# A change to a kernel

A Trainium2 kernel in Tile. Each change is traced through the code before it is run; then its result is given, and at the end why.

## The inputs

From the reference program:

~~~python
D_MODEL = 1024
BATCH = 1
SEQ = 256
DEPTH = 2
N_RET_HEADS = 4
RET_QK_DIM = D_MODEL // N_RET_HEADS
RET_V_DIM = 2 * RET_QK_DIM
RET_QK_TOTAL = N_RET_HEADS * RET_QK_DIM
RET_V_TOTAL = N_RET_HEADS * RET_V_DIM
RET_IN_WIDTH = 2 * RET_QK_TOTAL + 2 * RET_V_TOTAL
RET_CHUNK = 128
ROPE_BASE = 10000.0
POOL_WINDOWS = (2, 4, 8, 16)
POOL_GROUPS = len(POOL_WINDOWS)
POOL_GROUP_WIDTH = D_MODEL // POOL_GROUPS
D_FF = ((8 * D_MODEL // 3 + 255) // 256) * 256
N_EXPERTS = 8
TOP_K = 2
D_FF_EXPERT = 7 * D_MODEL // 2
MOE_BLOCK = 256
N_MOD = 6
EPS = 1e-6
N_A = (DEPTH + 1) // 2
N_B = DEPTH // 2
kernel_name = 'hybrid_retention_pool_moe_adaln'
_drawn_inputs = setup_inputs
def setup_inputs(seed: int = 0) -> dict:
    key = jax.random.key(seed)
    ks = jax.random.split(key, 24)
    f32 = jnp.float32
    nrm = lambda k, shape, s: jax.random.normal(k, shape, f32) * s
    D = D_MODEL
    return {
        'x': nrm(ks[0], (BATCH, SEQ, D), 1.0),
        'c': nrm(ks[1], (BATCH, D), 1.0),
        'ada_w': nrm(ks[2], (DEPTH, D, N_MOD * D), 0.5 * D ** -0.5),
        'ada_b': nrm(ks[3], (DEPTH, N_MOD * D), 0.01),
        'norm_gain': 1.0 + nrm(ks[4], (DEPTH, 2, D), 0.05),
        'ret_w_in': nrm(ks[5], (N_A, D, RET_IN_WIDTH), D ** -0.5),
        'ret_gn_gain': 1.0 + nrm(ks[6], (N_A, RET_V_TOTAL), 0.05),
        'ret_w_out': nrm(ks[7], (N_A, RET_V_TOTAL, D), RET_V_TOTAL ** -0.5),
        'ffn_w_gate': nrm(ks[8], (N_A, D, D_FF), D ** -0.5),
        'ffn_w_up': nrm(ks[9], (N_A, D, D_FF), D ** -0.5),
        'ffn_w_down': nrm(ks[10], (N_A, D_FF, D), D_FF ** -0.5),
        'pool_w': nrm(ks[11], (N_B, POOL_GROUPS, POOL_GROUP_WIDTH, POOL_GROUP_WIDTH), POOL_GROUP_WIDTH ** -0.5),
        'pool_b': nrm(ks[12], (N_B, POOL_GROUPS, POOL_GROUP_WIDTH), 0.01),
        'pool_scale': 1.0 + nrm(ks[13], (N_B, D), 0.1),
        'moe_router': nrm(ks[14], (N_B, D, N_EXPERTS), D ** -0.5),
        'moe_w_gate': nrm(ks[15], (N_B, N_EXPERTS, D, D_FF_EXPERT), D ** -0.5),
        'moe_w_up': nrm(ks[16], (N_B, N_EXPERTS, D, D_FF_EXPERT), D ** -0.5),
        'moe_w_down': nrm(ks[17], (N_B, N_EXPERTS, D_FF_EXPERT, D), D_FF_EXPERT ** -0.5),
        'final_norm_gain': 1.0 + nrm(ks[18], (D,), 0.05),
    }
def setup_inputs(seed=0):
    import zlib
    import numpy as np
    out = dict(_drawn_inputs(seed))
    spreads = {}
    factors = {'ada_b': 3.062, 'ret_gn_gain': 5.315, 'pool_b': 23.048, 'pool_scale': 2.676}
    for name, (base, spread) in spreads.items():
        noise = np.random.default_rng([zlib.crc32(name.encode()), seed]).standard_normal(out[name].shape)
        drawn = base * np.exp(spread * noise) if base else spread * noise
        out[name] = __import__('jax').numpy.asarray(drawn.astype(out[name].dtype))
    for name, factor in factors.items():
        out[name] = (out[name] * factor).astype(out[name].dtype)
    return out
~~~

## The kernel

This version passes the check below. Parts that the changes do not touch are left out, as marked.

~~~python
import math
from collections import deque
from contextlib import ExitStack, contextmanager, nullcontext
import concourse.bass as bass
import concourse.tile as tile
from concourse import mybir
from concourse.bass import ds
from concourse._compat import with_exitstack
F = mybir.dt.float32
R = mybir.dt.float32r
I32 = mybir.dt.int32
AF = mybir.ActivationFunctionType
# ... lines 13 to 15 left out
SP = mybir.EngineType.SP
P = 128
D = 1024
KD = D // P
T = 256
TB = T // P
EPS = 1e-6
NH = 4
DV = 512
DFF = 2816
NFB = DFF // 256
NE = 8
DFE = 3584
NJ = DFE // 512
WINDOWS = (2, 4, 8, 16)
C_GAIN, C_ADAB, C_PB, C_PS, C_FG, C_GN, C_RT = 0, 32, 128, 136, 144, 152, 168
N_COLS = C_RT + 64
K_ID, K_TRI, K_IOTA, K_LOW, K_DM = 0, 128, 256, 384, 448
K_CS = K_DM + NH * 384
K_BAND = K_CS + 2 * TB * P
N_CONST = K_BAND + 4 * 384
W_FIRST = (8, 4, 0, 2)
W_REST = (5, 9, 1, 3, 6, 10, 7, 11)
N_RAW, N_SPL, N_E8, N_OHT = 6, 3, 4, 4
HALF = P // 2
N_WIDE = 3
WIDE = tuple(0 < p <= N_WIDE for p in range(NE))
_wide = iter([(p, j) for p in range(1, N_WIDE + 1) for j in range(NJ)])
# ... lines 44 to 51 stand in the diff
    nc = tc.nc
    cst = ctx.enter_context(tc.tile_pool(name="cst", bufs=1))
    act = ctx.enter_context(tc.tile_pool(name="act", bufs=1))
    sm = ctx.enter_context(tc.tile_pool(name="sm", bufs=3))
    psA = ctx.enter_context(tc.tile_pool(name="psA", bufs=6, space=PSUM))
    psT = ctx.enter_context(tc.tile_pool(name="psT", bufs=2, space=PSUM))
    def bank():
        return psA.tile([P, 512], F, tag="a", name="bank")
    def tbank():
        return psT.tile([P, 512], F, tag="t", name="tbank")
    def buf(tag, shape, bufs=1, dt=F, name=None):
        return act.tile([P] + shape, dt, tag=tag, name=name or tag, bufs=bufs)
    def w2(shape, name, dt=F):
        return buf("w2", shape, 4, dt, name)
    c1 = act.tile([1, D], F, tag="g_row", name="c1", bufs=1)
    nc.sync.dma_start(c1, c_row)
    xs = cst.tile([P, TB, D], F, name="xs")
    for b in range(TB):
        nc.sync.dma_start(xs[:, b], x[b * P:(b + 1) * P, :])
    kp = cst.tile([P, K_DM], F, name="kp")
    ident = kp[:, K_ID:K_ID + P]
    col = cst.tile([P, N_COLS], F, name="col")
    nc.sync.dma_start(ident, const[:, K_ID:K_ID + P])
    ada_first = act.tile([P, 2048], F, tag="raw", name="raw", bufs=N_RAW)
    nc.sync.dma_start(ada_first, ada_0[0])
    nc.sync.dma_start(col, cols)
# ... lines 78 to 81 left out
    nc.vector.tensor_add(fold, ident[:, 0:HALF], ident[:, HALF:P])
    cb = buf("cb", [2048])[:, :D]
    silu_c = nc.scalar.activation(c1, c1, AF.Silu)
    for h in range(2):
        ps = tbank()
        nc.tensor.matmul(ps, one[0:1].to_broadcast([1, P]), c1[:, 512 * h:512 * (h + 1)], start=True, stop=True)
        nc.vector.tensor_copy(cb[:, 512 * h:512 * (h + 1)], ps)
    def split(hi, lo, src):
        return nc.scalar.activation(hi, src, AF.Copy), nc.vector.tensor_sub(lo, src, hi.bitcast(F))
    @contextmanager
    def behind(*instructions):
        with ExitStack() as s:
            for i in instructions:
# ... lines 95 to 100 stand in the diff
            ring.append((tag, bufs, uses - 1))
        t = buf(tag, [2048], bufs, name="raw")
        n = 1024 if in_halves else 2048
        for c in range(0, 2048, n):
            nc.sync.dma_start(t[:, c:c + n], src[:, c:c + n])
        return t
    def weights(src, step=2048, held=((), (), (), ()), in_halves=False):
# ... lines 108 to 115 stand in the diff
                    splits.append(split(hi[:, strip], lo[:, strip], t[:, strip]))
            parts.append((hi, lo))
        def at(c, n=512):
            hi, lo = parts[c // 2048]
            return hi[:, c % 2048:c % 2048 + n], lo[:, c % 2048:c % 2048 + n]
        at.splits = splits
        return at
    def mm3(ps, xh, xl, wh, wl, start, stop):
        nc.tensor.matmul(ps, xh, wh, start=start, stop=False)
        nc.tensor.matmul(ps, xh, wl, start=False, stop=False)
        nc.tensor.matmul(ps, xl, wh, start=False, stop=stop)
    mod = cst.tile([P, 96], F, name="mod")
    def ada_sums(src, ms, w=None):
        if w is None:
            w = load(src)
        for s, m in zip((w[:, :D], w[:, D:]), ms):
            nc.vector.scalar_tensor_tensor(s, s, 1.0, cb, op0=ALU.mult, op1=ALU.mult, accum_out=mod[:, m:m + 1])
    ada_done = 0
    def ada_next(n):
        nonlocal ada_done
        for _ in range(n):
            if ada_done < 40:
# ... lines 138 to 140 left out
                if m % 8 == 6:
                    s = slice(m - 6, m + 2)
                    nc.vector.tensor_add(mod[:, s], mod[:, s], col[:, C_ADAB + m - 6:C_ADAB + m + 2])
    def mcol(l, m):
        return mod[:, 48 * l + 8 * m:48 * l + 8 * m + 8]
    def row_to(ps, cols4):
        for i in range(4):
            nc.tensor.transpose(ps[:, i * P:(i + 1) * P], cols4[:, i:i + 1].to_broadcast([P, P]), ident)
    def row(r, cols8, bank_of=None):
        for h in range(0, KD, 4):
            ps = (bank_of or tbank)()
            row_to(ps, cols8[:, h:h + 4])
            nc.scalar.activation(r[:, h * P:(h + 4) * P], ps, AF.Copy)
        return r
    def gain_of(l, i):
        c = C_GAIN + (2 * l + i) * KD
        return col[:, c:c + KD]
    def acol(l, s, gain):
        a = cst.tile([P, KD], F, name=f"acol{l}{s}")
        nc.vector.scalar_tensor_tensor(a, mcol(l, s + 1), 1.0, gain, op0=ALU.add, op1=ALU.mult)
        return a
    def rstd_of(ss, scale, n=1):
        v = sm.tile([P, n], F, tag="var", name="var")
        nc.vector.tensor_scalar(v, ss, scale, EPS, op0=ALU.mult, op1=ALU.add)
        s = sm.tile([P, n], F, tag="sd", name="sd")
        root = nc.scalar.activation(s, v, AF.Sqrt)
# ... lines 167 to 169 left out
    def norm_scale(b, junk):
        ss = sm.tile([P, 2], F, tag="ss", name="ss")
        v = sm.tile([P, 1], F, tag="var", name="var")
        for n in range(2):
            c = slice(512 * n, 512 * (n + 1))
            nc.scalar.activation(junk(n), xs[:, b, c], AF.Square, scale=D ** -0.5, accum_out=ss[:, n:n + 1])
            if n == 0:
                nc.vector.tensor_scalar(v, ss[:, 0:1], EPS, None, op0=ALU.add)
        s = sm.tile([P, 1], F, tag="sd", name="sd")
        root = nc.scalar.activation(s, ss[:, 1:2], AF.Sqrt, bias=v)
# ... lines 180 to 182 left out
    def table(func, after):
        t = sm.tile([P, 1], F, tag="tab", name="tab")
        nc.scalar.activation(t, after, func, scale=0.0)
    def normed(xn, b):
        rs, root = norm_scale(b, lambda n: xn[:, b, 512 * n:512 * (n + 1)])
        return root, nc.vector.tensor_scalar_mul(xn[:, b], xs[:, b], rs), rs
    def hT_parts():
        return buf("T_h", [KD, T], dt=R), buf("T_l", [KD, T], dt=R)
    def mod_f(vector, out, ps, a, s, k):
        if vector:
            nc.vector.tensor_scalar(out, ps, a[:, k:k + 1], s[:, k:k + 1], op0=ALU.mult, op1=ALU.add)
        else:
            nc.scalar.activation(out, ps, AF.Identity, scale=a[:, k:k + 1], bias=s[:, k:k + 1])
    def mod_T(hi, lo, ps, a, s, k, vector=False):
        t = w2([ps.shape[1]], "hT_f")
        mod_f(vector, t, ps, a, s, k)
        return split(hi, lo, t)
    def transpose4(src):
        ps = tbank()
        for i in range(4):
            nc.tensor.transpose(ps[:, i * P:(i + 1) * P], src[:, i * P:(i + 1) * P], ident)
        return ps
    def tok(b):
        return slice(b * P, (b + 1) * P)
    with behind(silu_c):
        table(AF.Sqrt, one)
    xn = buf("a8", [TB, D], 2, name="xn")
# ... lines 210 to 213 left out
    xT = buf("e8", [KD, T], N_E8, name="xT")
    for b in range(TB):
        for g in range(0, KD, 4):
            ps = transpose4(xn[:, b, g * P:(g + 4) * P])
            nc.scalar.activation(xT[:, g:g + 4, tok(b)], ps.rearrange("p (c t) -> p c t", c=4), AF.Copy)
    scale1 = cst.tile([P, KD], F, name="scale1")
    nc.vector.tensor_scalar(scale1, col[:, C_ADAB + 8:C_ADAB + 16], 1.0, None, op0=ALU.add)
    first = [[tbank() for _ in range(TB)]] + [[bank() for _ in range(TB)] for _ in range(3)]
    for k in range(KD):
        ada_sums(ada_0[k], (k, 8 + k), None if k else ada_first)
        nc.scalar.activation(mod[:, k:k + 1], mod[:, k:k + 1], AF.Identity, bias=col[:, C_ADAB + k:C_ADAB + k + 1])
        nc.vector.scalar_tensor_tensor(a1[:, k:k + 1], mod[:, 8 + k:9 + k], scale1[:, k:k + 1], gain_of(0, 0)[:, k:k + 1],
                                       op0=ALU.add, op1=ALU.mult)
        h_k = mod_T(hh[:, k], hl[:, k], xT[:, k], a1, mod, k)
        at = weights(w_0[k], 1024, held=((), h_k))
        for f in range(4):
            wh, wl = at(512 * f)
            for b in range(TB):
                mm3(first[f][b], hh[:, k, tok(b)], hl[:, k, tok(b)], wh, wl, k == 0, k == KD - 1)
    kd = buf("kd", [K_BAND - K_DM])
    nc.sync.dma_start(kd, const[:, K_DM:K_BAND])
    nc.sync.dma_start(kp[:, P:K_DM], const[:, P:K_DM])
    def rotary(pss):
        for b in range(TB):
            c0 = K_CS - K_DM + 2 * P * b
            cs = kd[:, c0:c0 + 2 * P].rearrange("p (s o d) -> p s o d", s=2, o=1)
            psv = pss[b].rearrange("p (a d) -> p a d", d=P)
            pc = w2([2, 2, P], "rot_c")
            qs = w2([2, 2, P], "rot_s")
            for d, i in ((pc, 0), (qs, 1)):
                nc.vector.tensor_mul(d.rearrange("p h s d -> p (h s) d"), psv, cs[:, i].to_broadcast([P, 4, P]))
            o = w2([2, 2, P], "rot_o")
# ... lines 246 to 248 left out
            yield b, ps.rearrange("p (c t) -> p c t", c=4)
    def win_done(f, pss, st):
        if f < 4:
            if f < 2:
                st["qk"] = buf("qk", [2, 4, T])
            d = st["qk"][:, f // 2]
            for b, ps in rotary(pss):
                nc.scalar.activation(d[:, :, tok(b)], ps, AF.Copy)
        else:
            h = f % 4
            if f"vy{h}" not in st:
                st[f"vy{h}"] = buf("a8", [2, TB, DV], 2)
            for b in range(TB):
                if f < 8:
                    nc.scalar.activation(st[f"vy{h}"][:, 0, b], pss[b], AF.Copy)
                else:
                    nc.scalar.activation(st[f"vy{h}"][:, 1, b], pss[b], AF.Silu)
    def scores(h, st):
        ps = tbank()
        i0 = 2 * (h % 2)
        q, k = st["qk"][:, 0], st["qk"][:, 1]
        for i in (i0, i0 + 1):
            nc.tensor.matmul(ps[:, 0:256], k[:, i, 0:P], q[:, i, :], start=(i == i0), stop=(i > i0))
        for i in (i0, i0 + 1):
            nc.tensor.matmul(ps[:, 256:384], k[:, i, P:T], q[:, i, P:T], start=(i == i0), stop=(i > i0))
        s = st[f"s{h}"] = buf("dT", [384], 2, name="sT")
        nc.vector.tensor_mul(s, ps[:, 0:384], kd[:, 384 * h:384 * (h + 1)])
    def attend(h, st):
# ... lines 277 to 290 left out
        rs, _ = rstd_of(mv[:, :, 1], 1.0, TB)
        for b in range(TB):
            nc.scalar.activation(y[:, b], y[:, b], AF.Copy, scale=rs[:, b:b + 1])
            ps = transpose4(y[:, b])
            for i in range(4):
                gain = col[:, C_GN + 4 * h + i:C_GN + 4 * h + i + 1]
                p1, hi = ps[:, i * P:(i + 1) * P], yT[:, 0, i, tok(b)]
# ... lines 298 to 305 left out
    st = {}
# ... lines 307 to 310 left out
    after = {0: [(attend, 0)], 2: [(attend, 1)], 4: [(scores, 2), (scores, 3)], 6: [(attend, 2)], 7: [(attend, 3)]}
    for i, f in enumerate(W_REST):
        at = weights(w_in[i])
# ... lines 314 to 324 left out
    for h in range(NH):
        yT = st[f"yT{h}"]
        at = weights(w_out[h])
        last = h == NH - 1
        steps = [(i, b) for i in range(4) for b in range(TB)]
        if last:
            steps = [(i, b) for b in range(TB) for i in range(4)]
# ... lines 332 to 342 left out
    for b in range(TB):
        root, scaled, _ = normed(xn, b)
# ... lines 345 to 349 left out
        else:
            with behind(root):
                table(AF.Silu, xs[:, b, 0:1])
        for g in range(0, KD, 4):
            ps = transpose4(xn[:, b, g * P:(g + 4) * P])
            for i in range(4):
                k = g + i
                h_done = mod_T(hh[:, k, tok(b)], hl[:, k, tok(b)], ps[:, i * P:(i + 1) * P], a, mcol(0, 3), k, i % 2)
    acc = [[bank() for _ in range(2)] for _ in range(TB)]
    def ffn_T(hd):
        ps = tbank().rearrange("p (c t) -> p c t", c=2)
        for b in range(TB):
            for c in range(2):
                nc.tensor.transpose(ps[:, c, tok(b)], hd[:, b, c * P:(c + 1) * P], ident)
        th = buf("dT", [2, 2, T], 2, R, name="dT")
        split(th[:, 0], th[:, 1], ps)
        return th
    def gu_block(j, hd_before):
        at = weights(f_gu[j], **{} if j else dict(step=1024, held=(early, early, late, late)))
        hd = w2([TB, 256], "ffn_h")
        pss = [bank() for _ in range(TB)]
        th = None
        steps = [(b, k) for b in range(TB) for k in range(KD)] if j == 0 else [(b, k) for k in range(KD) for b in range(TB)]
        for i, (b, k) in enumerate(steps):
            if i == 8 and j:
                th = ffn_T(hd_before)
            wh, wl = at(512 * k)
            mm3(pss[b], hh[:, k, tok(b)], hl[:, k, tok(b)], wh, wl, k == 0, k == KD - 1)
        for b in range(TB):
            sg = w2([256], "sg")
            nc.scalar.activation(sg, pss[b][:, 0:256], AF.Silu)
            nc.vector.tensor_mul(hd[:, b], pss[b][:, 256:512], sg)
        return hd, th
    def down_weights(j):
        return weights(f_dn[:, 2048 * j:2048 * (j + 1)])
    def down_block(j, at, th, c, b):
        for n in range(2):
            wh, wl = at(1024 * c + 512 * n)
            mm3(acc[b][n], th[:, 0, c, tok(b)], th[:, 1, c, tok(b)], wh, wl, j == 0 and c == 0, j == NFB - 1 and c == 1)
    hd = None
    for j in range(NFB):
        hd, th = gu_block(j, hd)
        if 0 < j < NFB - 1:
            at = down_weights(j - 1)
            for c in range(2):
                for b in range(TB):
                    down_block(j - 1, at, th, c, b)
        with behind(*h_done):
            ada_next(ADA_F[j])
        if j == 7:
            g_row = row(buf("g_row", [D]), mcol(0, 5))
            gs = cst.tile([P, KD], F, name="gs")
            nc.vector.tensor_mul(gs, mcol(1, 2), col[:, C_PS:C_PS + KD])
            gsb = cst.tile([P, KD], F, name="gsb")
            nc.vector.tensor_mul(gsb, gs, col[:, C_PB:C_PB + KD])
            r = buf("qk", [2, D], name="pool_rows")
            gs_row, gsb_row = row(r[:, 0], gs), row(r[:, 1], gsb)
            a_p, s_p = acol(1, 0, gain_of(1, 0)), mcol(1, 0)
        if j == 9:
            assert ada_done == 40
            a_m, s_m = acol(1, 3, gain_of(1, 1)), mcol(1, 3)
            rt0 = col[:, C_RT:C_RT + NE * KD].rearrange("p (k e) -> p k e", e=NE)
            rt = cst.tile([P, KD, NE], F, name="rt")
            nc.vector.tensor_mul(rt, rt0, a_m.rearrange("p (k o) -> p k o", o=1).to_broadcast([P, KD, NE]))
            ps = tbank()
# ... lines 415 to 419 left out
    table(AF.Sqrt, hd[:, 1, 0:1])
    last = [(NFB - 2, down_weights(NFB - 2), th)]
    kb = buf("cb", [2048], name="kb")[:, :N_CONST - K_BAND]
    nc.sync.dma_start(kb, const[:, K_BAND:N_CONST])
    wp = load(pool_w)
# ... lines 425 to 428 left out
    last.append((NFB - 1, down_weights(NFB - 1), ffn_T(hd)))
    for b in range(TB):
        for j, at, th in last:
            for c in range(2):
                down_block(j, at, th, c, b)
    xn = buf("T_l", [TB, D], name="xn_p")
    hT = buf("a8", [TB, KD, P], 2, name="hT_p")
    hw = buf("kd", [TB, D], name="hw")
    for b in range(TB):
# ... lines 438 to 440 left out
        nc.vector.tensor_add(xs[:, b], xs[:, b], gsb_row)
    ring.append(ring.popleft())
    r = buf("raw", [2, D], N_RAW, name="m_rows")
    am_row, sm_row = row(r[:, 0], a_m, bank), row(r[:, 1], s_m, bank)
    xm = buf("T_h", [TB, D], name="xm")
    xT = []
    def turn_xs(b):
        xT.append(buf("dT", [KD, P], 2, name="xT_r"))
        for g in range(0, KD, 4):
            ps = transpose4(xs[:, b, g * P:(g + 4) * P])
# ... lines 451 to 453 left out
            else:
                nc.scalar.activation(d, ps.rearrange("p (c t) -> p c t", c=4), AF.Copy)
    def band(ps, n, rows, src, start, stop):
        for i in range(2):
            g = 2 * n + i
            nc.tensor.matmul(ps[:, 256 * i:256 * (i + 1)], kb[:, 384 * g:384 * (g + 1)][:, rows],
                             src[:, 256 * g:256 * (g + 1)], start=(start and i == 0), stop=(stop and i == 1))
    for b in range(TB):
        pooled = [bank() for _ in range(2)]
# ... lines 463 to 466 left out
        if b:
            for n in range(2):
                band(pooled[n], n, slice(2 * P, 3 * P), hw[:, 0], True, False)
            turn_xs(0)
        for n in range(2):
            ps = bank()
# ... lines 473 to 477 left out
            nc.scalar.activation(hw[:, b, 512 * n:512 * (n + 1)], ps, AF.Copy)
        for n in range(2):
            band(pooled[n], n, slice(b * P, (b + 1) * P), hw[:, b], b == 0, True)
            c = slice(512 * n, 512 * (n + 1))
            nc.vector.tensor_add(xs[:, b, c], xs[:, b, c], pooled[n])
            nc.vector.tensor_mul(xm[:, b, c], xs[:, b, c], am_row[:, c])
    lg = cst.tile([P, TB, NE], F, name="lg")
    turn_xs(1)
    for b in range(TB):
        rs, root = norm_scale(b, lambda n: w2([512], "junk"))
        ps = tbank()
        for k in range(KD):
            nc.tensor.matmul(ps[:, 0:NE], xT[b][:, k], rt[:, k], start=(k == 0), stop=(k == KD - 1))
        nc.vector.scalar_tensor_tensor(lg[:, b], ps[:, 0:NE], rs, lg0, op0=ALU.mult, op1=ALU.add)
        if b == 0:
            for c in (slice(0, 512), slice(512, 1024)):
                nc.vector.scalar_tensor_tensor(xm[:, b, c], xm[:, b, c], rs, sm_row[:, c], op0=ALU.mult, op1=ALU.add)
# ... lines 495 to 498 left out
    above = buf("oh", [TB, NE, 2, NE], name="above")
    gt, eq = above[:, :, :, 0], above[:, :, :, 1]
    low = kp[:, K_LOW:K_LOW + 64].rearrange("p (o e j) -> p o e j", o=1, e=NE).to_broadcast([P, TB, NE, NE])
    nc.vector.tensor_tensor(eq, lg_j, lg_e, op=ALU.is_equal)
    nc.vector.tensor_tensor(gt, lg_j, lg_e, op=ALU.is_gt)
    nc.vector.tensor_mul(eq, eq, low)
    sel = small([TB, NE], "sel")
    nc.vector.tensor_reduce(sel, above.rearrange("p b e i j -> p b e (i j)"), axis=AX.X, op=ALU.add)
# ... lines 507 to 538 stand in the diff
    nc.tensor.matmul(ps[:, 8:16], tri, sel[:, 1], start=True, stop=False)
    nc.tensor.matmul(ps[:, 8:16], ones, sel[:, 0], start=False, stop=True)
    slot = small([TB, NE], "slot")
    nc.vector.tensor_copy(slot, ps[:, 0:16].rearrange("p (b e) -> p b e", b=TB))
    iota = kp[:, K_IOTA:K_IOTA + P]
    def gating():
        mx = small([TB], "mx")
        nc.vector.tensor_reduce(mx, lg, axis=AX.X, op=ALU.max)
        gate = small([TB, NE], "gate")
        bc = lambda a: a.rearrange("p (b o) -> p b o", o=1).to_broadcast([P, TB, NE])
        nc.vector.tensor_sub(gate, lg, bc(mx))
        nc.scalar.activation(gate, gate, AF.Exp)
        nc.vector.tensor_mul(gate, gate, sel)
        den = small([TB], "den")
        nc.vector.tensor_reduce(den, gate, axis=AX.X, op=ALU.add)
# ... lines 554 to 565 stand in the diff
        tmp = buf("oh", [4 * N * N], name="tmp")
        over = tmp[:, 0:2 * N * N].rearrange("p (e i j) -> p e i j", e=N, i=2)
        nc.vector.tensor_tensor(over[:, :, 1], cj, ce, op=ALU.is_equal)
        nc.vector.tensor_tensor(over[:, :, 0], cj, ce, op=ALU.is_gt)
        lower = kp[:, K_LOW:K_LOW + 64].rearrange("p (e j) -> p e j", e=NE)[:, 1:, 1:]
# ... lines 571 to 576 stand in the diff
        part = tmp[:, 3 * N * N:].rearrange("p (r e) -> p r e", r=N)
        def take(a, out):
            nc.vector.tensor_mul(part, at, a.rearrange("p (o e) -> p o e", o=1).to_broadcast([P, N, N]))
            nc.vector.tensor_reduce(out, part, axis=AX.X, op=ALU.add)
        place = small([N], "place")
# ... lines 582 to 593 stand in the diff
        nc.vector.tensor_scalar(room[:, 1:], room[:, 1:], float(HALF), None, op0=ALU.add)
        more = small([NE], "more")
        nc.vector.tensor_sub(more, cnt, room)
        most = small([1], "most")
        nc.vector.tensor_reduce(most, more, axis=AX.X, op=ALU.max)
# ... lines 599 to 605 stand in the diff
            if narrow:
                nc.vector.tensor_scalar(oh[:, b].rearrange("p (o s) -> p o s", o=2),
                                        iota[:, 0:HALF].rearrange("p (o s) -> p o s", o=1).to_broadcast([P, 2, HALF]),
                                        slots[b], sels[b], op0=ALU.is_equal, op1=ALU.mult)
            else:
# ... lines 611 to 640 stand in the diff
    def up(at, xe, narrow=False):
        ps = bank()
        for k in range(KD):
            wh, wl = at(512 * k)
            if narrow:
                mm2(ps, xe[:, k], wh, wl, k == 0, k == KD - 1)
# ... lines 647 to 655 stand in the diff
    def moe_T(hd):
# ... lines 657 to 663 stand in the diff
        return t
    def fold_T(gu):
        ps = tbank().rearrange("p (g c t) -> p g c t", g=2, c=4)
        for i, a in enumerate(gu):
            for c in range(4):
                nc.tensor.matmul(ps[:, i, c], a[:, c * P:(c + 1) * P], fold, start=True, stop=True)
        sg = w2([4, HALF], "sg_n")
# ... lines 671 to 679 stand in the diff
                wh, wl = at(1024 * c + 512 * n)
                if narrow:
# ... lines 682 to 705 stand in the diff
    ready = {0: prepare(xe_of(0), pick(slot, 0), pick(sel, 0), True)}
# ... lines 707 to 782 stand in the diff
            rs, _ = norm_scale(b, lambda n: o[:, 512 * n:512 * (n + 1)])
            for c in (slice(0, 512), slice(512, 1024)):
                nc.vector.scalar_tensor_tensor(o[:, c], xs[:, b, c], rs, f_row[:, c], op0=ALU.mult, op1=ALU.mult)
                nc.sync.dma_start(out[b * P:(b + 1) * P, c], o[:, c])
    finish()
    most = nc.values_load(most_i[0:1, 0:1], min_val=0, max_val=T,
                          skip_runtime_bounds_check_because="a count of 256 tokens at most")
    with tc.If(most > 0):
        slot2 = cst.tile([P, TB, NE], F, name="slot2")
        nc.vector.tensor_sub(slot2, slot, room.rearrange("p (o e) -> p o e", o=1).to_broadcast([P, TB, NE]))
        with tc.For_i(0, NE, 1) as e:
            se = sm.tile([P, TB, 1], F, tag="slot_e", name="slot_e")
            nc.vector.tensor_copy(se, slot2[:, :, ds(e, 1)])
            ge = sm.tile([P, TB, 1], F, tag="gate_e", name="gate_e")
            nc.vector.tensor_copy(ge, gate[:, :, ds(e, 1)])
            sl = sm.tile([P, TB, 1], F, tag="sel_e", name="sel_e")
            nc.vector.tensor_copy(sl, sel[:, :, ds(e, 1)])
            xe, ohT, steps = prepare(buf("a8", [2, KD, P], 2, R, name="xe"), [se[:, b] for b in range(TB)],
                                     [sl[:, b] for b in range(TB)])
            for step in steps:
                step()
# ... lines 804 to 812 stand in the diff
    import numpy as np
    f32 = np.float32
    k = np.zeros((P, N_CONST), f32)
    k[:, K_ID:K_ID + P] = np.eye(P)
    k[:, K_TRI:K_TRI + P] = np.triu(np.ones((P, P)), 1)
    k[:, K_IOTA:K_IOTA + P] = np.arange(P)
    k[:, K_LOW:K_LOW + 64] = np.tril(np.ones((NE, NE)), -1).reshape(1, 64)
    t = np.arange(T)
    for g, w in enumerate(WINDOWS):
        m = ((t[None, :] >= t[:, None]) & (t[None, :] - t[:, None] < w)) / np.minimum(t + 1, w)[None, :].astype(np.float64)
        m = m - np.eye(T)
# ... lines 824 to 834 left out
    half = 128
    inv = f32(10000.0) ** (-np.arange(half, dtype=f32) / f32(half))
# ... lines 837 to 842 left out
def _layout(i):
    import numpy as np
    A = {n: np.asarray(a) for n, a in i.items()}
    def cols(a):
        return np.ascontiguousarray(a.reshape(-1, P).T)
# ... lines 848 to 850 left out
    r = {"x": A["x"].reshape(T, D)}
# ... lines 852 to 854 left out
    r["c_row"] = A["c"].reshape(1, D)
    r["const"] = _constants()
    w = A["ada_w"].transpose(0, 2, 1).reshape(96, P, D)
    r["ada_0"] = w[:16].reshape(2, KD, P, D).transpose(1, 2, 0, 3).reshape(KD, P, 2048)
    r["ada"] = w[16:].reshape(40, 2, P, D).transpose(0, 2, 1, 3).reshape(40, P, 2048)
# ... lines 860 to 862 left out
    r["w_out"] = A["ret_w_out"][0].reshape(4, 4, P, D).transpose(0, 2, 1, 3).reshape(4, P, 4096)
    r["f_gu"] = np.concatenate([tiles(A[n][0], 256) for n in ("ffn_w_gate", "ffn_w_up")], 3).reshape(NFB, P, 4096)
    r["f_dn"] = A["ffn_w_down"][0].reshape(22, P, D).transpose(1, 0, 2).reshape(P, 22 * D)
    r["pool_w"] = A["pool_w"][0].reshape(4, 2, P, 256).transpose(2, 0, 1, 3).reshape(P, 2048)
    for n, s in (("m_g", "moe_w_gate"), ("m_u", "moe_w_up")):
        r[n] = A[s][0].reshape(NE, KD, P, NJ, 512).transpose(0, 3, 2, 1, 4).reshape(NE * NJ * P, 4096)
    r["m_d"] = A["moe_w_down"][0].reshape(NE, NJ, 4, P, D).transpose(0, 1, 3, 2, 4).reshape(NE * NJ * P, 4096)
    return {n: np.ascontiguousarray(a) for n, a in r.items()}
def kernel(**inputs):
# ... lines 872 to 875 left out
    for name, a in _layout(inputs).items():
        arrays[f"in_{name}_dram"] = a
        args.append(nc.dram_tensor(f"in_{name}_dram", a.shape, mybir.dt.from_np(a.dtype), kind="ExternalInput").ap())
    args.append(nc.dram_tensor("out_0_dram", (T, D), F, kind="ExternalOutput").ap())
# ... lines 880 to 882 left out
    return r.results[0]["out_0_dram"].reshape(1, T, D)
~~~

## The check

Each version is built for the chip and then run in the instruction-level simulator with its race detector on. The run must end, and the outputs must be finite and agree with the reference within bounds. A version can fail by a data race, a semaphore race, a deadlock, NaN or inf, wrong values, a read of memory that it has not written, or a refusal by the build. The simulator fills memory that was never written with NaN and refuses most reads of bytes that still belong to an earlier tile. Tile gives a tile its slot at its first write; tiles of one tag take their slots in the order in which the code first writes them, while other ready work may be reordered; a deadlock over slots is found when the kernel is built.

## Change 1, to the kernel above

~~~diff
--- before.py
+++ after.py
@@ -44,8 +44,11 @@
 _narrow = iter([(p, j) for p in range(N_WIDE + 1, NE) for j in range(NJ)])
 BLOCKS = [(0, j) for j in range(NJ)] + [next(_wide if t % 7 in (0, 2, 4) else _narrow) for t in range(7 * NJ)]
 assert len(set(BLOCKS)) == NE * NJ and BLOCKS[-1] == (NE - 1, NJ - 1)
+PROGRAM = [("d", BLOCKS[i - 2]) if what == "d" else (what, BLOCKS[i]) for i in range(NE * NJ + 2) for what in "gud"
+           if (i > 1 if what == "d" else i < NE * NJ)]
+AHEAD = 4
 ALWAYS = math.inf
-SPARE = ((8, "a8", 2, 2), (11, "kd", 1, 3), (12, "qk", 1, 10), (12, "cb", 1, ALWAYS), (9, "T_l", 1, ALWAYS))
+SPARE = ((8, "a8", 2, 2), (11, "kd", 1, 3))
 ADA_B, ADA_O, ADA_F = (1, 1, 1, 1, 1, 1, 1, 1), (3, 3, 0, 0), (0, 0, 4, 4, 3, 3, 3, 3, 3, 3, 0)
 @with_exitstack
 def trunk(ctx, tc, x, cols, c_row, const, ada_0, ada, w_0, w_in, w_out, f_gu, f_dn, pool_w, m_g, m_u, m_d, out):
@@ -95,6 +98,11 @@
                 s.enter_context(tc.issue_after(i.ins))
             yield
     ring = deque([("raw", N_RAW, ALWAYS)] * N_RAW)
+    halves = deque([("w_hi", "w_lo", N_SPL)] * N_SPL)
+    def halves_of():
+        tag_hi, tag_lo, bufs = halves[0]
+        halves.rotate(-1)
+        return buf(tag_hi, [2048], bufs, R, name="w_hi"), buf(tag_lo, [2048], bufs, R, name="w_lo")
     def load(src, in_halves=False):
         tag, bufs, uses = ring.popleft()
         if uses > 1:
@@ -108,8 +116,7 @@
         parts, splits = [], []
         for h in range(0, src.shape[1], 2048):
             t = load(src[:, h:h + 2048], in_halves)
-            hi = buf("w_hi", [2048], N_SPL, R)
-            lo = buf("w_lo", [2048], N_SPL, R)
+            hi, lo = halves_of()
             for c in range(0, 2048, step):
                 strip = slice(c, c + step)
                 with behind(*held[len(splits)]):
@@ -507,32 +514,36 @@
     chosen = nc.vector.tensor_scalar(sel, sel, 2.0, None, op0=ALU.is_lt)
     for c in (slice(0, 512), slice(512, 1024)):
         nc.vector.scalar_tensor_tensor(xm[:, 1, c], xm[:, 1, c], rs, sm_row[:, c], op0=ALU.mult, op1=ALU.add)
-    n_blocks = NE * NJ
     expert = [0] + [None] * (NE - 1)
     def sources():
-        def rows(a, i):
-            p, j = BLOCKS[i]
-            if p == 0:
-                return a[j * P:(j + 1) * P, :]
-            if expert[p] is None:
-                expert[p] = nc.values_load(place_i[0:1, p - 1:p], engines=[SP], min_val=1, max_val=NE - 1,
+        for what, (p, j) in PROGRAM:
+            a = dict(g=m_g, u=m_u, d=m_d)[what]
+            if p and expert[p] is None:
+                expert[p] = nc.values_load(known[0][0:1, p - 1:p], engines=[SP], min_val=1, max_val=NE - 1,
                                            skip_runtime_bounds_check_because="a permutation of 1 to 7")
-            return a[ds((expert[p] * NJ + j) * P, P), :]
-        for i in range(n_blocks + 2):
-            if i < n_blocks:
-                yield rows(m_g, i)
-                yield rows(m_u, i)
-            if i > 1:
-                yield rows(m_d, i - 2)
-    srcs = sources()
+            rows = a[ds((expert[p] * NJ + j) * P, P), :] if p else a[j * P:(j + 1) * P, :]
+            for h in range(2):
+                yield rows[:, 2048 * h:2048 * (h + 1)]
+    halves.append(("cb", "T_l", 1))
     once = [ring[i][:2] + (1,) for i in range(2)]
     ring.rotate(-2)
     for place, *spare in SPARE:
         ring.insert(place, tuple(spare))
     ring.extendleft(reversed(once))
-    ps = tbank()
-    for _ in range(2):
-        nc.tensor.matmul(ps, ident, xs[:, 1, 0:512], start=True, stop=True)
+    feed, stream = sources(), deque()
+    def fetch(step=2048):
+        src = next(feed, None)
+        if src is not None:
+            t, (hi, lo) = load(src), halves_of()
+            for c in range(0, 2048, step):
+                split(hi[:, c:c + step], lo[:, c:c + step], t[:, c:c + step])
+            stream.append((hi, lo))
+    def next_weights():
+        pair = [stream.popleft() for _ in range(2)]
+        def at(c, n=512):
+            hi, lo = pair[c // 2048]
+            return hi[:, c % 2048:c % 2048 + n], lo[:, c % 2048:c % 2048 + n]
+        return at
     ps = tbank()
     tri = kp[:, K_TRI:K_TRI + P]
     nc.tensor.matmul(ps[:, 0:8], tri, sel[:, 0], start=True, stop=True)
@@ -554,12 +565,13 @@
         nc.vector.reciprocal(den, den)
         nc.vector.tensor_mul(gate, gate, bc(den))
         return gate, row(buf("g_row", [D], name="g2_row"), mcol(1, 5))
-    def ordering():
+    def ordering(known):
         N = NE - 1
         ps = tbank()
         for b in range(TB):
             nc.tensor.matmul(ps[:, 0:NE], ones, sel[:, b], start=(b == 0), stop=(b == TB - 1))
         cnt = small([NE], "cnt")
+        yield
         nc.vector.tensor_copy(cnt, ps[:, 0:NE])
         cj = cnt[:, 1:].rearrange("p (o j) -> p o j", o=1).to_broadcast([P, N, N])
         ce = cnt[:, 1:].rearrange("p (e o) -> p e o", o=1).to_broadcast([P, N, N])
@@ -571,6 +583,7 @@
         nc.vector.tensor_mul(over[:, :, 1], over[:, :, 1], lower)
         rank = small([N], "rank")
         nc.vector.tensor_reduce(rank, over.rearrange("p e i j -> p e (i j)"), axis=AX.X, op=ALU.add)
+        yield
         at = tmp[:, 2 * N * N:3 * N * N].rearrange("p (r e) -> p r e", r=N)
         nc.vector.tensor_tensor(at, rank.rearrange("p (o e) -> p o e", o=1).to_broadcast([P, N, N]),
                                 iota[:, 0:N].rearrange("p (r o) -> p r o", o=1).to_broadcast([P, N, N]), op=ALU.is_equal)
@@ -582,12 +595,14 @@
         take(iota[:, 1:NE], place)
         place_i = cst.tile([P, N], I32, name="place_i")
         nc.vector.tensor_copy(place_i, place)
+        yield
         placed = []
         for name, a in (("slot", slot), ("sel", sel), ("gate", gate)):
             t = small([TB, N], name + "_p")
             for b in range(TB):
                 take(a[:, b, 1:], t[:, b])
             placed.append(t)
+            yield
         room = small([NE], "room")
         nc.vector.memset(room[:, 0:1], float(HALF))
         nc.vector.tensor_scalar(room[:, 1:], rank, float(N_WIDE), float(HALF), op0=ALU.is_lt, op1=ALU.mult)
@@ -599,7 +614,7 @@
         nc.vector.tensor_scalar(most, most, 0.0, None, op0=ALU.max)
         most_i = cst.tile([P, 1], I32, name="most_i")
         nc.vector.tensor_copy(most_i, most)
-        return place_i, placed, room, most_i
+        known.extend([place_i, placed, room, most_i])
     def one_hot(slots, sels, narrow):
         oh = buf("oh", [TB, P])
         for b in range(TB):
@@ -611,30 +626,33 @@
                 nc.vector.tensor_scalar(oh[:, b], iota, slots[b], sels[b], op0=ALU.is_equal, op1=ALU.mult)
         return oh
     def prepare(xe, slots, sels, narrow=False):
-        oh = None
         ohT = buf("ohT", [T], N_OHT, R)
         ns = HALF if narrow else P
+        st = {}
+        def hot():
+            st["oh"] = one_hot(slots, sels, narrow)
         def gather(n):
-            nonlocal oh
-            if n == 0:
-                oh = one_hot(slots, sels, narrow)
-            ps = tbank()[:, 0:4 * ns]
+            oh = st["oh"]
+            ps = st[n] = tbank()[:, 0:4 * ns]
             for i in range(4):
                 c = slice(P * (4 * n + i), P * (4 * n + i + 1))
                 for b in range(TB):
                     nc.tensor.matmul(ps[:, i * ns:(i + 1) * ns], xm[:, b, c], oh[:, b, 0:ns], start=(b == 0), stop=(b == TB - 1))
-            ps = ps.rearrange("p (c t) -> p c t", c=4)
+        def parts(n):
+            ps = st.pop(n).rearrange("p (c t) -> p c t", c=4)
             k = slice(4 * n, 4 * (n + 1))
             if narrow:
                 split(xe[:, k, 0], xe[:, k, 1], ps)
             else:
                 split(xe[:, 0, k], xe[:, 1, k], ps)
         def back():
-            ps = tbank()
+            oh = st.pop("oh")
+            ps = st["back"] = tbank()
             for b in range(TB):
                 nc.tensor.transpose(ps[:, tok(b)], oh[:, b], ident)
-            nc.scalar.activation(ohT, ps[:, 0:T], AF.Copy)
-        return xe, ohT, [lambda n=n: gather(n) for n in range(2)] + [back]
+        def back_out():
+            nc.scalar.activation(ohT, st.pop("back")[:, 0:T], AF.Copy)
+        return xe, ohT, [hot, lambda: gather(0), lambda: parts(0), lambda: gather(1), lambda: (parts(1), back()), back_out]
     def mm2(ps, x, wh, wl, start, stop):
         nc.tensor.matmul(ps, x, wh, start=start, stop=False)
         nc.tensor.matmul(ps, x, wl, start=False, stop=stop)
@@ -647,9 +665,11 @@
             else:
                 mm3(ps, xe[:, 0, k], xe[:, 1, k], wh, wl, k == 0, k == KD - 1)
         return ps
-    def hidden(pg, pu):
+    def silu(pg):
         sg = w2([512], "sg")
         nc.scalar.activation(sg, pg, AF.Silu)
+        return sg
+    def hidden(sg, pu):
         hd = w2([512], "moe_h")
         nc.vector.tensor_mul(hd, pu, sg)
         return hd
@@ -657,7 +677,7 @@
         ps = transpose4(hd)
         th = buf("dT", [2, 4, P], 2, R, name="dT")
         split(th[:, 0], th[:, 1], ps.rearrange("p (c t) -> p c t", c=4))
-        return th
+        yield th
     def take_out(ps, name):
         t = w2([512], name)
         nc.scalar.activation(t, ps, AF.Copy)
@@ -671,9 +691,10 @@
         nc.scalar.activation(sg, ps[:, 0], AF.Silu)
         hd = w2([4, HALF], "h_n")
         nc.vector.tensor_mul(hd, ps[:, 1], sg)
+        yield None
         th = buf("dT", [4, 2, HALF], 2, R, name="dT")
         split(th[:, :, 0], th[:, :, 1], hd)
-        return th
+        yield th
     def down(at, th, ye, first, last, narrow=False):
         for c in range(4):
             for n in range(2):
@@ -682,24 +703,40 @@
                     mm2(ye[n], th[:, c], wh, wl, first and c == 0, last and c == 3)
                 else:
                     mm3(ye[n], th[:, 0, c], th[:, 1, c], wh, wl, first and c == 0, last and c == 3)
-    def combine(ye, ohT, gates, g2_row, last=False):
-        yp = buf("kd", [1 if last else 2, D], dt=F if last else R, name="yp")
-        def take(n):
-            c = slice(512 * n, 512 * (n + 1))
-            t = yp[:, 0, c] if last else w2([512], "y_g")
-            nc.vector.tensor_mul(t, ye[n], g2_row[:, c])
-            if not last:
-                split(yp[:, 0, c], yp[:, 1, c], t)
+    def combine(ye, ohT, gates, g2_row, y_g, last=False):
+        st = {}
+        half = lambda n: slice(512 * n, 512 * (n + 1))
+        def scaled():
+            to = y_g
+            if last:
+                st["yp"] = buf("kd", [1, D], name="yp")
+                to = st["yp"][:, 0]
+            for n in range(2):
+                nc.vector.tensor_mul(to[:, half(n)], ye[n], g2_row[:, half(n)])
+        def upper():
+            st["yp"] = buf("kd", [2, D], dt=R, name="yp")
+            for n in range(2):
+                nc.scalar.activation(st["yp"][:, 0, half(n)], y_g[:, half(n)], AF.Copy)
+        def lower():
+            yp = st["yp"]
+            for n in range(2):
+                nc.vector.tensor_sub(yp[:, 1, half(n)], y_g[:, half(n)], yp[:, 0, half(n)].bitcast(F))
         def give(n, b):
-            c = slice(512 * n, 512 * (n + 1))
-            ps = tbank()
+            ps, yp = tbank(), st["yp"]
+            st["ps"] = ps
             if last:
-                nc.tensor.matmul(ps, ohT[:, tok(b)].bitcast(F), yp[:, 0, c], start=True, stop=True)
+                nc.tensor.matmul(ps, ohT[:, tok(b)].bitcast(F), yp[:, 0, half(n)], start=True, stop=True)
             else:
-                nc.tensor.matmul(ps, ohT[:, tok(b)], yp[:, 0, c], start=True, stop=False)
-                nc.tensor.matmul(ps, ohT[:, tok(b)], yp[:, 1, c], start=False, stop=True)
-            nc.vector.scalar_tensor_tensor(xs[:, b, c], ps, gates[b], xs[:, b, c], op0=ALU.mult, op1=ALU.add)
-        return [lambda: (take(0), take(1))] + [lambda n=n, b=b: give(n, b) for n in range(2) for b in range(TB)]
+                for i in range(2):
+                    nc.tensor.matmul(ps, ohT[:, tok(b)], yp[:, i, half(n)], start=(i == 0), stop=(i == 1))
+        def add(n, b):
+            c = half(n)
+            nc.vector.scalar_tensor_tensor(xs[:, b, c], st.pop("ps"), gates[b], xs[:, b, c], op0=ALU.mult, op1=ALU.add)
+        steps = [scaled] if last else [scaled, upper, lower]
+        for n in range(2):
+            for b in range(TB):
+                steps += [lambda n=n, b=b: give(n, b), lambda n=n, b=b: add(n, b)]
+        return steps
     pick = lambda a, e: [a[:, b, e:e + 1] for b in range(TB)]
     xe_n = buf("a8", [2, KD, 2, HALF], 2, R, name="xe_n")
     xe_of = lambda p: buf("a8", [2, KD, P], 2, R, name="xe") if WIDE[p] else xe_n[:, (p > 0) * (p + 1) % 2]
@@ -707,76 +744,84 @@
     for run in ready[0][2]:
         run()
     with behind(root, chosen):
-        coming = weights(next(srcs), 1024)
-    def behind_next():
-        return behind(*coming.splits[len(coming.splits) // 2]) if coming else nullcontext()
-    def advance():
-        nonlocal coming
-        at, src = coming, next(srcs, None)
-        coming = None if src is None else weights(src)
-        return at
+        for _ in range(2):
+            fetch(1024)
     steps, first_steps = [], []
     def step():
         if first_steps or steps:
             (first_steps or steps).pop(0)()
-    def turned_of(i, parts):
-        return moe_T(parts) if WIDE[BLOCKS[i][0]] else fold_T(parts)
     def picked(a, placed, p):
         return pick(a, 0) if p == 0 else pick(placed, p - 1)
-    outs, ths = {}, {}
-    def down_of(i):
-        p, j = BLOCKS[i]
-        if j == 0:
-            outs[p] = [bank(), bank()]
-        down(advance(), ths.pop(i), outs[p], j == 0, j == NJ - 1, not WIDE[p])
-        if j == NJ - 1 and p < NE - 1:
-            while steps:
-                steps.pop(0)()
-            steps.extend(combine(outs[p], ready[p][1], picked(gate, gate_p, p), g2_row))
-            steps.pop(0)()
+    y_gs = buf("qk", [2, D], name="y_g")
+    gates, mid, ths, outs, known = {}, {}, {}, {}, []
+    turning = None
+    def finish_combine(p):
+        steps.extend(combine(outs[p], ready[p][1], picked(gate, known[1][2], p), g2_row, y_gs[:, len(outs) % 2], p == NE - 1))
     def prepare_next(p):
+        slot_p, sel_p, _ = known[1]
         ready[p] = prepare(xe_of(p), pick(slot_p, p - 1), pick(sel_p, p - 1), not WIDE[p])
         first_steps.extend(ready[p][2])
-    mid = None
-    for i, (p, j) in enumerate(BLOCKS):
-        wide = WIDE[p]
-        pg = up(advance(), ready[p][0], not wide)
-        with behind_next():
-            if not wide:
-                g_out = take_out(pg, "g_out")
-            if i:
-                ths[i - 1] = turned_of(i - 1, mid)
+    def turn(block=None):
+        nonlocal turning
+        if block is not None:
+            turning = block, (moe_T if WIDE[block[0]] else fold_T)(mid.pop(block))
+        if turning is not None:
+            th = next(turning[1])
+            if th is not None:
+                ths[turning[0]] = th
+                turning = None
+    with tc.manual_schedule():
+        while len(stream) < AHEAD:
+            fetch()
+        for n, (what, block) in enumerate(PROGRAM):
+            p, j = block
+            wide = WIDE[p]
+            if what == "d":
+                if j == 0:
+                    outs[p] = [bank(), bank()]
+                if block == BLOCKS[-1]:
+                    turn(block)
+                    while block not in ths:
+                        turn()
+                down(next_weights(), ths.pop(block), outs[p], j == 0, j == NJ - 1, not wide)
+                fetch()
+                if j == NJ - 1:
+                    while p == NE - 1 and (first_steps or steps):
+                        step()
+                    finish_combine(p)
+                    if p < NE - 1:
+                        steps.pop(-11)()
+            else:
+                if what == "g":
+                    while first_steps and first_steps[0] in ready[p][2]:
+                        step()
+                ps = up(next_weights(), ready[p][0], not wide)
+                fetch()
+                i = BLOCKS.index(block)
+                if what == "g":
+                    gates[block] = silu(ps) if wide else take_out(ps, "g_out")
+                    if i:
+                        turn(BLOCKS[i - 1])
+                else:
+                    sg = gates.pop(block)
+                    mid[block] = hidden(sg, ps) if wide else (sg, take_out(ps, "u_out"))
+                    turn()
+                    if block == (0, 0):
+                        gate, g2_row = gating()
+                        steps.extend([lambda it=ordering(known): next(it, None)] * 8)
+                    if p == 0 and j == 4:
+                        prepare_next(1)
+                    if p == 0 and j == 5:
+                        prepare_next(N_WIDE + 1)
+                    if wide and j == NJ - 1 and p < N_WIDE or not wide and j == 4 and N_WIDE < p < NE - 1:
+                        prepare_next(p + 1)
             step()
-        pu = up(advance(), ready[p][0], not wide)
-        with behind_next():
-            mid = hidden(pg, pu) if wide else (g_out, take_out(pu, "u_out"))
-            if p == 0 and j == 4:
-                prepare_next(1)
-            if p == 0 and j == 5:
-                prepare_next(N_WIDE + 1)
-            if wide and j == NJ - 1 and p < N_WIDE or not wide and j == 4 and N_WIDE < p < NE - 1:
-                prepare_next(p + 1)
+            fetch()
+        f_row = row(buf("raw", [2048], N_RAW, name="f_row")[:, :D], col[:, C_FG:C_FG + KD])
+        table(AF.Sqrt, xs[:, 0, 0:1])
+        while steps:
             step()
-        if i > 1:
-            down_of(i - 2)
-            step()
-        if i == 1:
-            with behind_next():
-                gate, g2_row = gating()
-                place_i, (slot_p, sel_p, gate_p), room, most_i = ordering()
-        if i == n_blocks - 8:
-            f_row = row(buf("qk", [D], name="f_row"), col[:, C_FG:C_FG + KD])
-    ths[n_blocks - 1] = turned_of(n_blocks - 1, mid)
-    down_of(n_blocks - 2)
-    while steps:
-        step()
-    last = coming
-    down_of(n_blocks - 1)
-    steps += combine(outs[NE - 1], ready[NE - 1][1], picked(gate, gate_p, NE - 1), g2_row, True)
-    with behind(last.splits[-1][0]):
-        table(AF.Sqrt, xs[:, 0, 0:1])
-    while steps:
-        step()
+    place_i, _, room, most_i = known
     def finish():
         for b in range(TB):
             o = buf("a8", [D], 2, name="o")
@@ -804,9 +849,9 @@
             ye = [bank(), bank()]
             for j in range(NJ):
                 at = ds((e * NJ + j) * P, P)
-                hd = hidden(up(weights(m_g[at, :]), xe), up(weights(m_u[at, :]), xe))
-                down(weights(m_d[at, :]), moe_T(hd), ye, j == 0, j == NJ - 1)
-            for step in combine(ye, ohT, [ge[:, b] for b in range(TB)], g2_row):
+                hd = hidden(silu(up(weights(m_g[at, :]), xe)), up(weights(m_u[at, :]), xe))
+                down(weights(m_d[at, :]), next(moe_T(hd)), ye, j == 0, j == NJ - 1)
+            for step in combine(ye, ohT, [ge[:, b] for b in range(TB)], g2_row, y_gs[:, 0]):
                 step()
         finish()
 def _constants():
~~~

### Trace

1. The diff, hunk by hunk.
   - Constants: adds `PROGRAM` (g, u, d items) and `AHEAD = 4`; `SPARE` keeps only a8 and kd.
   - `halves`/`halves_of`: a rotation over w_hi/w_lo (3), later joined by ("cb","T_l",1).
   - `weights` takes its halves there.
   - `sources`, `fetch`, `next_weights`: half-block stream; the expert index comes from `known[0]`; two dummy matmuls are gone.
   - `ordering(known)` becomes a generator that holds one tbank over a yield.
   - `prepare`: six steps; a tbank is held from `gather` to `parts` and from `back` to `back_out`.
   - `silu`/`hidden` are split; `moe_T` and `fold_T` become generators.
   - `combine`: 11 steps (9 if last); `give` takes a tbank, and `add`, a later step, reads it; y_g lies in tag qk.
   - Main loop: rewritten under `tc.manual_schedule()`; `f_row` moves to tag raw.
   - Overflow branch: adapted to the new calls.

2. Do the halves run out? Fetches 1 to 3 take w_hi/w_lo and fetch 4 takes cb/T_l, whose former owners `kb` and `xn_p` have finished. Each item pops two pairs through matmuls and only then fetches twice, so a fetch needs one slot freed by matmuls already written. The rotation w, w, w, cb matches the pop order. Every fetched tile is 2048 floats, as `hl` was. `at` reaches c up to 4095, so index 0 or 1. Closed.

3. Do the spare ring entries collide? With six raw and four e8 entries, only the kd insert lands at the end. Loads 1 to 5 are raw, 11 a8, 14 kd, 23 a8, 26 kd, 37 kd. Item m issues fetches 2m+3 and 2m+4, so load 23 falls in item 10, d of (0,1), and load 37 in item 17, g of (0,6). `prepare_next(1)` comes in item 12 and the first combine at d of (0,6), so a8 and kd are no longer lent by then. Lines 425 to 428 are left out and could alter the ring; nothing here rests on them.

4. Is `known` filled in time? `ordering` has six yields and finishes on its seventh call. The calls fall at u0, g1, u1, g2, u2, d0, g3. The first reader of `known` is `prepare_next(1)` at u of block 4. `gating()` defines `gate` and `g2_row` before the first combine. Closed.

5. PSUM banks of psA (6): at most one wide and one narrow expert hold two output banks each, four together. `pg` and `pu` are evacuated by `silu`, `take_out` or `hidden` in their own item. Output banks are emptied at once by `steps.pop(-11)()`. That index is the new `scaled`, because 11 steps were just appended. Expert 4's outputs end at t = 14 and expert 5's start at t = 15. Closed.

6. y_g parity: combine(4) sees `outs` = {0,1,4}, index 1; combine(1) sees four keys, index 0. Combine(4)'s `lower` has run by then, at u of t = 16 (step 7). No overwrite.

7. psT has `bufs=2`. Which steps hold a tbank across items? `give` to `add`, `gather` to `parts`, `back` to `back_out`, and `ordering` over its first yield. `step()` always prefers `first_steps`. Can a `gather` start between a `give` and its `add`? Count t from the first block after expert 0.
   - Wide t: 0, 2, 4, 7, 9, 11, 14, ...; expert 1 ends at t = 14, with its d at 16.
   - Narrow t: 1, 3, 5, 6, 8, 10, 12 for expert 4, with its last d at 14. Then 13, 15, 17, 19, 20 are j = 0..4 of expert 5.
   - Combine(0) begins at t = 1 and its ten remaining steps are long done by t = 14.
   - t = 14 u: `prepare_next(2)`, step `hot`. d: combine(4), `scaled` at once, ten left; the step is `gather(0)`.
   - t = 15: `parts(0)`, `gather(1)`, `parts(1), back`.
   - t = 16 g (block (2,0)): the while loop runs `back_out`, then `upper` of combine(4). u: `lower`. d: combine(1) is appended and its `scaled` run; the step is a `give` of combine(4). Left: 7 + 10 = 17.
   - t = 17, 18, 19: three steps each, 8 left. t = 20 g: one more, 7 left.

8. From the 17, ten steps have run: the seven of combine(4), then `upper`, `lower` and `give(0, 0)` of combine(1). The head of `steps` is now `add(0, 0)`, so one tbank is held.

9. t = 20 u is block (5,4), narrow with j == 4, so `prepare_next(p + 1)` puts six entries in `first_steps`. The step there is `hot`. At t = 20 d the step is `gather(0)`, whose `ps = st[n] = tbank()` takes the second slot. The pending `add(0, 0)` now waits behind five more `first_steps`.

10. t = 21 g calls `turn(BLOCKS[i - 1])`, that is `fold_T`, before the item's `step()`. `fold_T` opens `tbank()`, a third live tile for two slots. One slot is freed only by `parts(0)`, the step after this turn; the other only by `add(0, 0)`, several items later.

11. Can later ready work break the knot? The region sits in `tc.manual_schedule()`, which by its name keeps the written order. Per engine this still closes. The fold matmul needs a release by VectorE's `add` or by the copy and subtraction of `parts(0)`. On VectorE those come after `nc.vector.tensor_mul(hd, ps[:, 1], sg)`, which reads the fold matmul's result. The Trainium skill describes the VectorE and ScalarE queues as strict FIFO. Hence matmul waits on release, release waits behind the mul, and the mul waits on the matmul. Only free reordering, as in the earlier version's scheduling, would let `add` go first.

12. Do earlier places do the same? The twelve steps of `prepare_next(1)` and `prepare_next(4)` hold one tbank plus the turn's one: two. `ordering` holds one plus a turn: two. At t = 14 to 16 no `give` is pending beside the gathers. The first triple is at t = 21.

13. Overflow branch: `next(moe_T(hd))` returns th, and y_g is indexed in the still live qk tile. `f_row` holds one raw slot and leaves five. Nothing found there.

14. Weighing: no race or wrong operand was found. The three-for-two demand on psT follows from fixed counts, not from timing, and is a slot cycle that the build would be expected to find. The remaining doubt is how strictly the manual schedule keeps the written order. The forecast is a deadlock.

Verdict before the run: it deadlocks (chance of passing: 12 in 100).

### Result

The version deadlocked.

~~~text
DeadlockException: Deadlock detected!
Tile tbank_6787 (needed by I-6788, InstMatmult from kernel.py::689) is waiting for a slot of tag 't' of pool 'psT' (bufs=2); all of that tag's slots are held by tbank_6662, tbank_6739.
Tile raw_6989 (needed by I-6990, InstDMACopy from kernel.py::113) is waiting for a slot of tag 'raw' (without tag= or offset=, a tile's tag is its name) of pool 'act' (bufs=6); all of that tag's slots are held by raw_6802, raw_6909, raw_6926, raw_6949, raw_6958, raw_6980.
If the tiles on a line above must be live at the same time, raise bufs= for their tag or give some of them another tag.
  line 925, in kernel: with tile.TileContext(nc) as tc:
~~~

## Trying a fix

Steps 8 to 10 found it. They put tbank_6662 at `give(0, 0)` and tbank_6739 at `gather(0)`, the two slots of `psT`; tbank_6787 is the next `fold_T` matmul's tile. The raw_6989 line, with its six holders, is the stalled split work behind it.

~~~diff
--- before.py
+++ after.py
@@ -759,4 +759,6 @@
         steps.extend(combine(outs[p], ready[p][1], picked(gate, known[1][2], p), g2_row, y_gs[:, len(outs) % 2], p == NE - 1))
     def prepare_next(p):
+        if len(steps) % 2:
+            steps.pop(0)()
         slot_p, sel_p, _ = known[1]
         ready[p] = prepare(xe_of(p), pick(slot_p, p - 1), pick(sel_p, p - 1), not WIDE[p])
~~~

Each combine leaves ten steps after `scaled`, so an odd count means that `lower` or `add` comes next. Running it before the gather's steps frees the `give` bank; then at most `gather` and a turn share the two slots. Counting on to the end, the later calls of `prepare_next` meet an even or empty list. The new step only brings an addition forward. A fault behind this one, in the tail or the overflow branch, is the main risk. Chance of passing: 80 in 100.

The patched version deadlocked.

~~~text
DeadlockException: Deadlock detected!
Tile raw_10280 (needed by I-10229, BassTileLoopBlock from kernel.py::840) is waiting for a slot of tag 'raw' (without tag= or offset=, a tile's tag is its name) of pool 'act' (bufs=6); only 1 of that tag's slots is held (by f_row_10163), but this control-flow block can't start until as many are free as its body uses.
If the tiles on a line above must be live at the same time, raise bufs= for their tag or give some of them another tag.
  line 927, in kernel: with tile.TileContext(nc) as tc:
~~~

### A second try, on top of the first

The `psT` deadlock is gone; the first cause held, and its patch let the build reach a second fault. The message names a loop block that needs slots of tag 'raw'; only f_row_10163 holds one of the six. `f_row` takes it after the `PROGRAM` loop, and the `finish()` behind the overflow loop still reads it. `ring` holds six lasting 'raw' entries, and an expert's seven blocks make 42 loads, so the body wants all six slots while five are free. Step 13 wrongly took five as enough. The change set this off by moving `f_row` from "qk" to "raw". A repair needs a lasting place that the loop does not claim: `y_gs[:, 1]`. The eighth key of `outs` selects half 0 for the last narrow-side combines, the overflow passes `y_gs[:, 0]`, and half 1's last reader has been written.

~~~diff
--- before.py
+++ after.py
@@ -820,5 +820,5 @@
             step()
             fetch()
-        f_row = row(buf("raw", [2048], N_RAW, name="f_row")[:, :D], col[:, C_FG:C_FG + KD])
+        f_row = row(y_gs[:, 1], col[:, C_FG:C_FG + KD])
         table(AF.Sqrt, xs[:, 0, 0:1])
         while steps:
~~~

All six 'raw' slots become free before the loop, and no tile is added, so the space total cannot grow. Half 1 last serves expert 6, whose steps are run before the last `finish_combine`; the last combine writes into `yp`. Later overflow writes touch half 0 only, so `f_row` survives to both calls of `finish()`. The risk left is another tag that the loop body wants whole, or a run-time fault not reached so far. Chance of passing: 80 in 100.

The patched version passed the check.

The runs confirm that the build ends and the check passes; the patched version was not run on a chip. The first run tested the parity guard alone, and the second the `f_row` move on top of it. Both cure their faults, giving up one step's place in the queue. "the last narrow-side combines" is false: the eighth key selects half 0 for combine(3), which is wide, and for combine(7), which writes into `yp` instead. "Each combine leaves ten steps" is false of the last, which leaves eight.

## Why change 1 failed

The first deciding rule is two slots against three live tiles: a step that opens a tbank keeps its slot until the reader runs, and if another queue fills the second slot in between, no third tile may be opened, in the kept order, before one of the two readers when both readers come, on their own engines, behind instructions that wait on the third tile's matmul. The count comes from the code and the slot rule from the message. Before the change `give` and `gather` each opened and emptied their tbank in one call, so no queue could come between.

The second rule is that a control-flow block starts only when each tag has as many free slots as its body takes; a tile that is written before the loop and read after it has to lie outside those slots. It comes from the second message. Before the change `f_row` lay in "qk", of which the overflow loop takes no slot; the patch returns it there, in the free half of the tile that now owns the tag.

On a chip. The build stops while the instructions are being ordered, so no program exists and nothing reaches a chip.

The trace in hindsight. The forecast was right. Steps 7, 8 and 10 decided it: the recount again gives 17 entries after the d item at t = 16, ten run by the g item at t = 20, `add(0, 0)` at the head, and the third tbank in `fold_T` at t = 21.

Step 9 is false in "waits behind five more `first_steps`": six were added, `hot` and `gather(0)` have run, so four remain.

Step 11 guessed from the name that `tc.manual_schedule()` keeps the written order; the deadlock agrees with that guess. Whether free reordering would escape is not run. Its "On VectorE those come after" is false of the copy in `parts(0)`: `split` runs it on ScalarE, where it comes behind the `Silu` activation of `fold_T`, which waits on the same matmul, so the knot holds. Step 3 set aside left-out lines that might alter the ring.

Step 13 is false in its conclusion: it counted five raw slots beside `f_row` and found nothing, but the overflow loop could not start with five.

To carry over. When a change splits work into queued steps that hold a tile from one step to the next, and one queue can overtake another, count the live tiles of the tag at each place where a new queue is filled between an opening step and its reader. Include the tile that the main loop opens before its next step. When a change moves a tile that is read after a runtime loop, check that its tag leaves the loop body all the slots that it uses.
